# Layer trunk with gated heads, stick-breaking attention and squared-ReLU MLP

A Trainium2 kernel in raw Bass, and a series of changes to it. Each change is traced through the code, then its result is given.

The kernel runs `DEPTH` layers in a hardware loop on each engine: normalised tiles are transposed, projected for gated heads and then for stick-breaking heads, projected out, and sent through a squared-ReLU MLP. The sync engine loads weights into four `raw` slots; the activation engine writes a high part, the pool subtracts it to get the low part, and the tensor engine multiplies the parts in three passes. In the stick-breaking phase each pair of heads has 24 units, whose scores use six PSUM banks and whose `sp_`, `sph`, `carry` and `prob` buffers rotate over three slots. All ordering is by hand: each flag is a semaphore raised a fixed number of times per layer, and `level` turns layer and position into the count to wait for. Phases are separated by `phase_end` and `phase_start`.

## The inputs

The reference program's inputs, by name, type and shape:

~~~text
x: float32 [1, 1024, 1024]
attn_norm_g: float32 [2, 1024]
w_in: float32 [2, 1024, 3600]
conv_w: float32 [2, 4, 1024]
conv_b: float32 [2, 1024]
b_igate: float32 [2, 8]
b_fgate: float32 [2, 8]
q_norm_g: float32 [2, 64]
k_norm_g: float32 [2, 64]
out_norm_g: float32 [2, 1024]
w_out: float32 [2, 1024, 1024]
mlp_norm_g: float32 [2, 1024]
w_up: float32 [2, 1024, 4096]
w_down: float32 [2, 4096, 1024]
~~~

## The kernel

This version passes the check below. Parts that the changes do not touch are left out, as marked.

~~~python
from contextlib import ExitStack
import concourse.bass as bass
from concourse import mybir
F32 = mybir.dt.float32
F32R = mybir.dt.float32r
BF16 = mybir.dt.bfloat16
I32 = mybir.dt.int32
ALU = mybir.AluOpType
ACT = mybir.ActivationFunctionType
AX = mybir.AxisListType
P = 128
EPS = 1e-6
NO_SIGN = 0x7FFFFFFF
MASKED = -float(2 ** 100)
def trunk(nc, x, attn_norm_g, w_in, conv_w, conv_b, b_igate, b_fgate, q_norm_g, k_norm_g,
          out_norm_g, w_out, mlp_norm_g, w_up, w_down, out):
    _, SEQ, D = x.shape
    DEPTH = w_in.shape[0]
    HD = q_norm_g.shape[1]
    NH = b_igate.shape[1]
    DH = NH * HD
    FF = w_up.shape[2]
    CW = conv_w.shape[1]
    TT = SEQ // P
    KT = D // P
    NPAIR = NH // 2
    HALF = 512
    SLOTS = 4
    GROUP = 2
    NG = FF // (GROUP * P)
    O_SB = 4 * DH + 2 * NH
    CH = NH * TT
    VW = HD + 1
    QSC = float(HD) ** -0.5
    SBLK = HALF // P
    assert SEQ == 2 * HALF and KT == 8 and TT == 8 and CH == 64 and HD == 64
    OUT_USES = KT // SLOTS
    STICK_SLOTS = 3
# ... lines 39 to 41 left out
    resid_d = nc.dram_tensor("resid_scratch", (SEQ, D), F32, kind="Internal").ap()
    rows_d = nc.dram_tensor("rows_scratch", (CH, P + 1), F32, kind="Internal").ap()
# ... lines 44 to 47 left out
    with ctx:
        def sb(stack, name, shape, dt=F32):
            return stack.enter_context(nc.sbuf_tensor(name, shape, dt))
        def sem(name):
            return ctx.enter_context(nc.semaphore(name))
# ... lines 53 to 73 left out
        psum = [ctx.enter_context(nc.psum_tensor(f"bank{i}", [P, 512], F32)) for i in range(8)]
# ... lines 75 to 103 left out
        with ExitStack() as s:
# ... lines 105 to 107 left out
            rs = sb(s, "rs", [P, HALF])
            sp_ = sb(s, "sp", [P, 3, HALF])
            sph = sb(s, "sph", [P, 3, 2, HALF], F32R)
            carry = sb(s, "carry", [P, 3, HALF])
# ... lines 112 to 116 left out
        with ExitStack() as s:
            hid = sb(s, "hid", [P, 2, 2, GROUP, SEQ], F32R)
            h1 = sb(s, "h1", [P, 2, HALF])
            h2 = sb(s, "h2", [P, 2, HALF])
        const_done = sem("const_done")
        x_loaded = [sem(f"x_loaded{t}") for t in range(TT)]
        raw_loaded = [sem(f"raw_loaded{s}") for s in range(SLOTS)]
        hi_done = [sem(f"hi_done{s}") for s in range(SLOTS)]
        lo_done = [sem(f"lo_done{s}") for s in range(SLOTS)]
        phase_done = {e: sem(f"phase_done_{e}") for e in ("pe", "act", "dve", "pool", "sp")}
        small_loaded = sem("small_loaded")
        gain_loaded = sem("gain_loaded")
        resid_stored = sem("resid_stored")
        out_stored = sem("out_stored")
        rows_stored = sem("rows_stored")
        nm_loaded = sem("nm_loaded")
        wg_loaded = sem("wg_loaded")
        rt_loaded = [sem(f"rt_loaded{i}") for i in range(2)]
        steps = {e.engine: sem(f"steps_{i}") for i, e in enumerate((nc.tensor, nc.scalar, nc.vector, nc.gpsimd, nc.sync))}
        ready = {}
        def flag(name, per_layer):
            ready[name] = (sem(name), per_layer)
        def level(name, l, n):
            s, per = ready[name]
            return l * per + n
        def raise_(ins, name):
            ins.then_inc(ready[name][0], 1)
        def await_(eng, name, l, n):
            eng.wait_ge(ready[name][0], level(name, l, n))
        NT = 3 * TT
        NU = 2 * (SBLK + 2 * SBLK)
        NH4 = 2 * 2
        flag("tile_ready", NT)
        flag("scale_ready", 2 * TT)
        flag("tile_turned", 2 * NT)
        flag("turn_hi", 2 * NT)
        flag("turn_lo", 2 * NT)
        flag("out_psum", 2 * TT)
        flag("resid_new", TT)
        flag("small_pe", 1)
        flag("wg_hi", 1)
        flag("wg_lo", 1)
        flag("gate_pe", 5)
        flag("gate_dve", 5)
        flag("gate_act", 2)
        flag("m_proj", 8 * NPAIR)
        flag("m_evac", 8 * NPAIR)
        flag("m_conv", 2 * NPAIR)
        flag("m_esig", 2 * NPAIR)
        flag("m_qk", 2 * NPAIR)
        flag("m_args", 2 * NPAIR)
        flag("m_masked", NPAIR)
        flag("m_exp", 2 * NPAIR)
# ... lines 170 to 182 left out
        flag("s_sq", 4 * NPAIR)
        flag("s_sum", 4 * NPAIR)
        flag("s_rs", 4 * NPAIR)
        flag("s_qk", 4 * NPAIR)
        flag("s_v", 2 * NPAIR)
        flag("u_z", NU * NPAIR)
# ... lines 189 to 193 left out
        flag("u_carry", NU * NPAIR)
        flag("u_e", NU * NPAIR)
        flag("u_prob", NU * NPAIR)
        flag("u_av", NU * NPAIR)
        flag("y_sq", NH4 * NPAIR)
        flag("y_ms", NH4 * NPAIR)
        flag("y_rs", NH4 * NPAIR)
        flag("y_done", NH4 * NPAIR)
        UPS = 2 * GROUP
# ... lines 203 to 208 left out
        flag("down_add", 2 * TT * NG)
        PHASES = 6
        def part(eng):
            eng.sem_inc(steps[eng.engine], 1)
        def phase_end(eng, name):
            part(eng)
            eng.drain().then_inc(phase_done[name], 1)
        def phase_start(eng, l, n, *others):
            for o in others:
                eng.wait_ge(phase_done[o], l * PHASES + n)
            part(eng)
        def raw_k(s):
            return raw[:, s].rearrange("p (k n) -> p k n", k=KT)
        def spl_k(s, h):
            return spl[:, s, h].rearrange("p (k n) -> p k n", k=KT)
        def use(l, s, n):
            return l * uses_layer[s] + n
        use_m = [0] * SLOTS
        use_s = uses_m
        use_out = [uses_m[s] + uses_s[s] for s in range(SLOTS)]
        use_mlp = [use_out[s] + OUT_USES for s in range(SLOTS)]
        units = [(j, b, k) for j in range(2) for b in range(2) for k in reversed(range(SBLK * (b + 1)))]
        assert len(units) == NU
        E_BANKS = (0, 1, 2, 3, 6, 7)
        def span(n):
            _, b, k = units[n]
            diag = k >= SBLK * b
            c0 = (k - SBLK * b) * P if diag else 0
            return c0, c0 + P if diag else 0, diag
        def top(n):
            _, b, k = units[n]
            return k == SBLK * (b + 1) - 1
        def y_bank(q):
            return psum[4 + q % 2]
        PASSES = ((0, 0), (0, 1), (1, 0))
        ROW_W, ROW_B, ROW_Q, ROW_K = 0, CW * KT, (CW + 1) * KT, (CW + 1) * KT + 1
        N_SMALL = ROW_K + 1
        SMALL_DMAS = 8
        block = ctx.enter_context(nc.Block())
        @block.sync
        def _(sp):
            for t in range(TT):
                sp.dma_start(resid[:, t], xin_v[:, t]).then_inc(x_loaded[t], 16)
            def load(s, l, n, dst, src):
                sp.wait_ge(lo_done[s], use(l, s, n))
                part(sp)
                sp.dma_start(dst, src).then_inc(raw_loaded[s], 16)
            with sp.Fori(0, DEPTH) as l:
                w_in_v = w_in[l].rearrange("(k p) n -> p k n", p=P)
                w_up_v = w_up[l].rearrange("(k p) n -> p k n", p=P)
                with sp.Fori(0, NPAIR) as hp:
                    for s in range(SLOTS):
                        load(s, l, use_m[s] + hp, raw_k(s), w_in_v[:, :, bass.ds(s * DH + hp * P, P)])
                load(3, l, use_out[3], raw[:, 3], w_out[l, 3 * P:4 * P, :])
                with sp.Fori(0, NPAIR) as hp:
                    for s in range(STICK_SLOTS):
                        load(s, l, use_s[s] + hp, raw_k(s), w_in_v[:, :, bass.ds(O_SB + s * DH + hp * P, P)])
                for s in range(STICK_SLOTS):
                    load(s, l, use_out[s], raw[:, s], w_out[l, s * P:(s + 1) * P, :])
                for s in range(SLOTS):
                    load(s, l, use_out[s] + 1, raw[:, s], w_out[l, (SLOTS + s) * P:(SLOTS + s + 1) * P, :])
                phase_start(sp, l, 4, "pe", "act", "dve", "pool")
                sp.wait_ge(resid_stored, l * 16 + 16)
                for t in range(TT):
                    if t >= 2:
                        await_(sp, "resid_new", l, t - 1)
                    sp.dma_start(rtile[:, t % 2], resid_v[:, t]).then_inc(rt_loaded[t % 2], 16)
                with sp.Fori(0, NG) as g:
                    for s in range(GROUP):
                        load(s, l, use_mlp[s] + g, raw_k(s), w_up_v[:, :, bass.ds((g * GROUP + s) * P, P)])
                    for s in range(GROUP):
                        load(GROUP + s, l, use_mlp[GROUP + s] + g, raw[:, GROUP + s],
                             w_down[l, bass.ds((g * GROUP + s) * P, P), :])
            phase_start(sp, DEPTH - 1, PHASES, "dve")
            sp.dma_start(out_v, resid[:]).then_inc(out_stored, 16)
            sp.wait_ge(out_stored, 16)
        @block.tensor
        def _(pe):
            def turn(l, n):
                await_(pe, "tile_ready", l, n + 1)
                for b in range(2):
                    i = 2 * n + b
                    if i >= 4:
                        await_(pe, "turn_lo", l, i - 3)
                    for k in range(4):
                        ins = pe.transpose(psum[i % 4][:, k * P:(k + 1) * P],
                                           turned[:, n % 2, (4 * b + k) * P:(4 * b + k + 1) * P], ident[:])
                    raise_(ins, "tile_turned")
            def project_f(l, s, n, banks, done):
                pe.wait_ge(lo_done[s], use(l, s, n) + 1)
                for h in range(2):
                    for k in range(KT):
                        for i, (a, b) in enumerate(PASSES):
                            ins = pe.matmul(psum[banks[h]][:], spl_k(s, a)[:, k, :],
                                            act_t[:, b, k, h * HALF:(h + 1) * HALF],
                                            start=(k == 0 and i == 0), stop=(k == KT - 1 and i == 2))
                    raise_(ins, done)
            def project_t(l, slots, n, place, done, per_bank):
                for s in slots:
                    pe.wait_ge(lo_done[s], use(l, s, n) + 1)
                for t in range(TT):
                    for k in range(KT):
                        for i, (a, b) in enumerate(PASSES):
                            rhs = spl[:, slots[0]:slots[-1] + 1, b, k * P:(k + 1) * P]
                            ins = pe.matmul(place(t), act_t[:, a, k, t * P:(t + 1) * P], rhs,
                                            start=(k == 0 and i == 0), stop=(k == KT - 1 and i == 2))
                    if t % per_bank == per_bank - 1:
                        raise_(ins, done)
            def up(l, g, first=False):
                for i in range(UPS):
                    s, h = i // 2, i % 2
                    if h == 0:
                        pe.wait_ge(lo_done[s], use(l, s, use_mlp[s] + g) + 1)
                    if not first:
                        await_(pe, "square", l, UPS * g + i + 1 - UPS)
                    for k in range(KT):
                        for q, (a, b) in enumerate(PASSES):
                            ins = pe.matmul(psum[i][:], spl_k(s, a)[:, k, :], act_t[:, b, k, h * HALF:(h + 1) * HALF],
                                            start=(k == 0 and q == 0), stop=(k == KT - 1 and q == 2))
                    raise_(ins, "up_psum")
            def down(l, g, buf, first=False):
                for s in range(GROUP):
                    pe.wait_ge(lo_done[GROUP + s], use(l, GROUP + s, use_mlp[GROUP + s] + g) + 1)
                for i in range(2 * TT):
                    t, h = i // 2, i % 2
                    if i == 0:
                        await_(pe, "hid_lo", l, UPS * g + UPS)
                    if not (first and i < 4):
                        await_(pe, "down_add", l, 2 * TT * g + i - 3)
                    for k in range(GROUP):
                        for q, (a, b) in enumerate(PASSES):
                            ins = pe.matmul(psum[4 + i % 4][:], hid[:, buf, a, k, t * P:(t + 1) * P],
                                            spl[:, GROUP + k, b, h * HALF:(h + 1) * HALF],
                                            start=(k == 0 and q == 0), stop=(k == GROUP - 1 and q == 2))
                    raise_(ins, "down_psum")
            pe.wait_ge(const_done, 1)
            with pe.Fori(0, DEPTH) as l:
                phase_start(pe, l, 0, "act", "dve")
                pe.wait_ge(small_loaded, (l + 1) * (16 * SMALL_DMAS))
                part(pe)
                raise_(pe.transpose(psum[7][:, 0:N_SMALL], small_rows[0:N_SMALL, :], ident[0:N_SMALL, 0:N_SMALL]), "small_pe")
                for t in range(TT):
# ... lines 351 to 360 left out
                raise_(ins, "gate_pe")
                await_(pe, "gate_dve", l, 2)
                pe.matmul(psum[1][0:CH, 0:P], glog[:].rearrange("p t h -> p (t h)"), tri_f[:], start=True, stop=True)
                raise_(pe.matmul(psum[2][0:CH, 0:P], gi[:].rearrange("p t h -> p (t h)"), ident[:],
                                 start=True, stop=True), "gate_pe")
                await_(pe, "gate_dve", l, 3)
                part(pe)
                pe.matmul(psum[3][0:1, 0:CH], brow[:, P - 1:P], ident[0:CH, 0:CH], start=True, stop=True)
                raise_(pe.matmul(psum[3][0:1, CH:2 * CH], cmax[:, 1, 64 + P - 1:64 + P], ident[0:CH, 0:CH],
                                 start=True, stop=True), "gate_pe")
                await_(pe, "gate_dve", l, 4)
                part(pe)
                raise_(pe.matmul(psum[4][0:CH, 0:1], mprev[:, :], ident[0:1, 0:1], start=True, stop=True), "gate_pe")
                await_(pe, "gate_dve", l, 5)
                part(pe)
                pe.transpose(psum[5][:, 0:CH], arow[:], ident[0:CH, 0:CH])
                raise_(pe.transpose(psum[5][:, CH:2 * CH], frow[:], ident[0:CH, 0:CH]), "gate_pe")
# ... lines 378 to 420 left out
                phase_start(pe, l, 3, "act", "dve", "pool")
                with pe.Fori(0, NPAIR) as hp:
                    await_(pe, "u_prob", l, hp * NU)
                    project_f(l, 0, use_s[0] + hp, (0, 1), "s_proj")
                    project_f(l, 1, use_s[1] + hp, (2, 3), "s_proj")
                    await_(pe, "y_done", l, hp * NH4)
                    project_t(l, (2,), use_s[2] + hp, lambda t: psum[4 + t // 4][:, (t % 4) * P:(t % 4 + 1) * P], "s_proj", 4)
                    for n in range(4):
                        await_(pe, "s_sq", l, 4 * hp + n + 1)
                        await_(pe, "s_rs", l, 4 * hp + max(n - 1, 0))
                        raise_(pe.matmul(psum[6 + n % 2][:], head_ones[:], sq[:], start=True, stop=True), "s_sum")
                    await_(pe, "s_qk", l, 4 * hp + 4)
                    await_(pe, "s_v", l, 2 * hp + 2)
                    def scores(n):
                        j, b, k = units[n]
                        c0, c1, diag = span(n)
                        hs = slice(j * HD, (j + 1) * HD)
                        await_(pe, "u_prob", l, NU * hp + max(n + 1 - len(E_BANKS), 0))
                        e = psum[E_BANKS[n % len(E_BANKS)]]
                        ins = pe.matmul(e[:, c0:HALF], qkt[hs, 1, k * P:(k + 1) * P], qkt[hs, 0, b * HALF + c0:(b + 1) * HALF],
                                        start=True, stop=False, skip_group_check=True)
                        if diag:
                            ins = pe.matmul(e[:, c0:c1], ident_b[:], after_mask[:], start=False, stop=False, skip_group_check=True)
                        raise_(ins, "u_z")
                    def exponents(n):
                        c0, c1, diag = span(n)
                        e = psum[E_BANKS[n % len(E_BANKS)]]
                        await_(pe, "u_lo", l, NU * hp + n + 1)
                        for h in range(2):
                            ins = pe.matmul(e[:, c0:HALF], suffix[:], sph[:, n % 3, h, c0:HALF], start=False,
                                            stop=(h == 1 and c1 == HALF), skip_group_check=True)
                        if c1 < HALF:
                            await_(pe, "u_carry", l, NU * hp + n)
                            ins = pe.matmul(e[:, c1:HALF], minus_ones[:], carry[:, n % 3, c1:HALF], start=False,
                                            stop=True, skip_group_check=True)
                        raise_(ins, "u_e")
                    def values(n):
                        j, b, k = units[n]
                        c0, c1, diag = span(n)
                        await_(pe, "u_prob", l, NU * hp + n + 1)
                        if top(n) and 2 * j + b >= 2:
                            await_(pe, "y_done", l, NH4 * hp + 2 * j + b - 1)
                        y = y_bank(2 * j + b)
                        for q in range(c0 // P, SBLK):
                            ins = pe.matmul(y[:, q * HD:(q + 1) * HD], prob[:, n % 3, q * P:(q + 1) * P],
                                            vs[:, k, j * HD:(j + 1) * HD], start=top(n), stop=(k == 0), skip_group_check=True)
                        raise_(ins, "u_av")
                    for n in range(NU + 4):
                        if 0 <= n - 3 < NU:
                            exponents(n - 3)
                        if n < NU:
                            scores(n)
                        if 0 <= n - 4 < NU:
                            values(n - 4)
                phase_end(pe, "pe")
                phase_start(pe, l, 4, "act", "dve")
                for t in range(TT):
                    turn(l, TT + t)
                for s in range(SLOTS):
                    pe.wait_ge(lo_done[s], use(l, s, use_out[s]) + 2)
                await_(pe, "turn_lo", l, 4 * TT)
                for t in range(TT):
                    for h in range(2):
                        if t >= 2:
                            await_(pe, "resid_new", l, t - 1)
                        bank = psum[4 + 2 * (t % 2) + h]
                        for k in range(KT):
                            w = spl if k < SLOTS else wo_more
                            for i, (a, b) in enumerate(PASSES):
# ... lines 490 to 509 left out
        def _(act):
            def hi(s, l, n, dst):
                act.wait_ge(raw_loaded[s], (use(l, s, n) + 1) * 16)
                act.activation(dst, raw[:, s], ACT.Copy).then_inc(hi_done[s], 1)
            def turn_hi(l, n):
                t = n % TT
                for b in range(2):
                    await_(act, "tile_turned", l, 2 * n + b + 1)
                    raise_(act.activation(act_t[:, 0, 4 * b:4 * b + 4, t * P:(t + 1) * P],
                                          psum[(2 * n + b) % 4][:].rearrange("p (k n) -> p k n", k=4), ACT.Copy), "turn_hi")
            def tile_scale(l, n, t):
                if n >= 2:
                    await_(act, "tile_turned", l, 2 * (n - 1))
                act.activation(turned[:, n % 2], resid[:, t], ACT.Square, accum_out=ssq[:, n % 2:n % 2 + 1])
                act.drain()
                act.activation(ssq[:, n % 2:n % 2 + 1], ssq[:, n % 2:n % 2 + 1], ACT.Ln, bias=eps_c[:, 0:1], scale=1.0 / D)
                act.drain()
                raise_(act.activation(rst[:, n % 2:n % 2 + 1], ssq[:, n % 2:n % 2 + 1], ACT.Exp, scale=-0.5), "scale_ready")
            act.preload_act_table_set("natural_log_exp_and_others")
            act.wait_ge(const_done, 1)
            with act.Fori(0, DEPTH) as l:
                phase_start(act, l, 0, "pe", "dve")
# ... lines 532 to 553 left out
                act.dma_start(gain[:], out_norm_g[l].unsqueeze(0).to_broadcast([P, D])).then_inc(gain_loaded, 16)
                await_(act, "gate_dve", l, 1)
                act.activation(gabs[:], gabs[:], ACT.Exp, scale=-1.0)
                act.drain()
                raise_(act.activation(gabs[:], gabs[:], ACT.Ln, bias=1.0), "gate_act")
                await_(act, "gate_dve", l, 5)
                act.dma_start(rows_d, nrow[:]).then_inc(rows_stored, 16)
                await_(act, "gate_pe", l, 5)
# ... lines 562 to 599 left out
                    await_(act, "m_yms", l, hp + 1)
                    act.activation(mss[:], mss[:], ACT.Ln, bias=eps_c[:, 0:1], scale=1.0 / HD)
                    act.drain()
                    raise_(act.activation(mss[:], mss[:], ACT.Exp, scale=-0.5), "m_yrs")
                phase_end(act, "act")
                phase_start(act, l, 3, "pe", "dve")
                with act.Fori(0, NPAIR) as hp:
                    for n in range(4):
                        await_(act, "s_proj", l, 6 * hp + n + 1)
                        await_(act, "s_sum", l, 4 * hp + n)
                        raise_(act.activation(sq[:], psum[n][:], ACT.Square), "s_sq")
                        await_(act, "s_sum", l, 4 * hp + n + 1)
                        await_(act, "s_qk", l, 4 * hp + n)
                        is_q = n < 2
                        act.activation(rs[:], psum[6 + n % 2][:], ACT.Ln, scale=1.0 if is_q else 1.0 / HD,
                                       bias=eps_c[:, 1:2] if is_q else eps_c[:, 0:1])
                        act.drain()
                        raise_(act.activation(rs[:], rs[:], ACT.Exp, scale=-0.5), "s_rs")
                    for b in range(2):
                        await_(act, "s_proj", l, 6 * hp + 5 + b)
                        raise_(act.activation(vs[:, 4 * b:4 * b + 4], psum[4 + b][:].rearrange("p (t n) -> p t n", t=4), ACT.Copy), "s_v")
                    for s in range(STICK_SLOTS):
                        hi(s, l, use_s[s] + hp + 1, spl[:, s, 0])
                    def log_part(n):
                        c0, _, _ = span(n)
                        u = sp_[:, n % 3, c0:HALF]
                        await_(act, "u_abs", l, NU * hp + n + 1)
                        act.activation(u, u, ACT.Exp, scale=-1.0)
                        act.drain()
                        raise_(act.activation(u, u, ACT.Ln, bias=1.0), "u_ln")
                    def hi_part(n):
                        c0, _, _ = span(n)
                        await_(act, "u_sp", l, NU * hp + n + 1)
                        await_(act, "u_e", l, NU * hp + max(n - 2, 0))
                        raise_(act.activation(sph[:, n % 3, 0, c0:HALF], sp_[:, n % 3, c0:HALF], ACT.Copy), "u_hi")
                    def weights(n):
                        c0, _, _ = span(n)
                        await_(act, "u_e", l, NU * hp + n + 1)
                        await_(act, "u_av", l, NU * hp + max(n - 2, 0))
                        raise_(act.activation(prob[:, n % 3, c0:HALF], psum[E_BANKS[n % len(E_BANKS)]][:, c0:HALF], ACT.Exp), "u_prob")
                    def finish(n):
                        j, b, k = units[n]
                        if k:
                            return
                        q = 2 * j + b
                        await_(act, "u_av", l, NU * hp + n + 1)
                        raise_(act.activation(sq[:, 0:SBLK * HD], y_bank(q)[:, 0:SBLK * HD], ACT.Square), "y_sq")
                        await_(act, "y_ms", l, NH4 * hp + q + 1)
                        act.activation(yss[:], yss[:], ACT.Ln, bias=eps_c[:, 0:1], scale=1.0 / HD)
                        act.drain()
                        raise_(act.activation(yss[:], yss[:], ACT.Exp, scale=-0.5), "y_rs")
# ... lines 651 to 661 left out
                for s in range(SLOTS):
                    hi(s, l, use_out[s] + 1, wo_more[:, s, 0])
                for t in range(TT):
                    turn_hi(l, TT + t)
# ... lines 666 to 673 left out
                for s in range(SLOTS):
                    hi(s, l, use_mlp[s], spl[:, s, 0])
                phase_end(act, "act")
                phase_start(act, l, 5, "pe", "dve")
                def hidden(l, g, buf, more):
# ... lines 679 to 688 left out
                    if more:
                        for s in range(GROUP):
                            hi(s, l, use_mlp[s] + g + 1, spl[:, s, 0])
                def next_down(l, g):
                    await_(act, "down_psum", l, 2 * TT * (g + 1))
                    for s in range(GROUP, SLOTS):
                        hi(s, l, use_mlp[s] + g + 1, spl[:, s, 0])
                hidden(l, 0, 0, "first")
                hidden(l, 1, 1, "yes")
# ... lines 698 to 704 left out
                next_down(l, NG - 3)
                hidden(l, NG - 1, 1, None)
                next_down(l, NG - 2)
                phase_end(act, "act")
        @block.gpsimd
        def _(pool):
            def lo(s, l, n, dst):
                pool.wait_ge(hi_done[s], use(l, s, n) + 1)
                pool.tensor_tensor(dst[:, 1], raw[:, s], dst[:, 0].bitcast(F32), ALU.subtract).then_inc(lo_done[s], 1)
            def select(dst, value, op, step):
                pool.memset(dst, value)
                pool.drain()
                pool.affine_select(out=dst, in_=dst, compare_op=op, fill=0.0, base=0, pattern=[[step, P]],
                                   channel_multiplier=-step)
                pool.drain()
            select(ident[:], 1.0, ALU.is_equal, 1)
            select(tri_f[:], 1.0, ALU.is_ge, 1)
            select(minus_ones[:], -1.0, ALU.is_ge, -1)
            pool.tensor_copy(suffix[:], minus_ones[:])
# ... lines 724 to 733 left out
            for j in range(2):
                pool.memset(head_ones[j * HD:(j + 1) * HD, j * HD:(j + 1) * HD], 1.0)
            pool.drain().then_inc(const_done, 1)
            with pool.Fori(0, DEPTH) as l:
                for s in range(SLOTS):
                    lo(s, l, use_m[s], spl[:, s])
                await_(pool, "wg_hi", l, 1)
                raise_(pool.tensor_tensor(wg[:, 1], wg_raw[:], wg[:, 0].bitcast(F32), ALU.subtract), "wg_lo")
                phase_end(pool, "pool")
                phase_end(pool, "pool")
                with pool.Fori(0, NPAIR) as hp:
                    await_(pool, "m_args", l, 2 * hp + 2)
                    part(pool)
                    view = nm[:].rearrange("p c j t -> p (c j) t")[:, :, 0:P]
                    raise_(pool.affine_select(out=view, in_=view, compare_op=ALU.is_ge, fill=MASKED, base=0,
                                              pattern=[[0, 2 * TT], [1, P]], channel_multiplier=-1), "m_masked")
                    for s in range(SLOTS):
                        lo(s, l, use_m[s] + hp + 1, spl[:, s])
                phase_end(pool, "pool")
                phase_start(pool, l, 3, "pe", "dve", "act")
                with pool.Fori(0, NPAIR) as hp:
                    for s in range(STICK_SLOTS):
                        lo(s, l, use_s[s] + hp + 1, spl[:, s])
                    for n in range(NU):
                        c0, c1, diag = span(n)
                        await_(pool, "u_sp", l, NU * hp + n + 1)
                        await_(pool, "u_carry", l, NU * hp + n)
                        await_(pool, "u_e", l, NU * hp + max(n - 1, 0))
                        part(pool)
                        dst, src = carry[:, (n + 1) % 3], carry[:, n % 3]
                        if diag:
                            ins = pool.tensor_copy(dst[:, c0:c1], sp_[:, n % 3, c0:c1])
                        if c1 < HALF:
                            ins = pool.tensor_tensor(dst[:, c1:HALF], src[:, c1:HALF], sp_[:, n % 3, c1:HALF], ALU.add)
                        raise_(ins, "u_carry")
                phase_end(pool, "pool")
                for s in range(SLOTS):
                    lo(s, l, use_out[s] + 1, wo_more[:, s])
                for s in range(SLOTS):
                    lo(s, l, use_mlp[s], spl[:, s])
                phase_end(pool, "pool")
                def hid_lo(l, g, buf, more):
                    for q in range(UPS):
                        await_(pool, "hid_hi", l, UPS * g + q + 1)
                        cols = slice((q % 2) * HALF, (q % 2 + 1) * HALF)
                        raise_(pool.tensor_tensor(hid[:, buf, 1, q // 2, cols], h2[:, q % 2], hid[:, buf, 0, q // 2, cols].bitcast(F32),
                                                  ALU.subtract), "hid_lo")
                    if more:
                        for s in range(GROUP):
                            lo(s, l, use_mlp[s] + g + 1, spl[:, s])
                def next_down(l, g):
                    for s in range(GROUP, SLOTS):
                        lo(s, l, use_mlp[s] + g + 1, spl[:, s])
                hid_lo(l, 0, 0, True)
                hid_lo(l, 1, 1, True)
# ... lines 789 to 800 left out
        def _(dve):
            def turn_lo(l, n):
                t = n % TT
                for b in range(2):
                    await_(dve, "turn_hi", l, 2 * n + b + 1)
                    cells = (slice(None), slice(4 * b, 4 * b + 4), slice(t * P, (t + 1) * P))
                    raise_(dve.tensor_tensor(act_t[:, 1][cells], psum[(2 * n + b) % 4][:].rearrange("p (k n) -> p k n", k=4),
                                             act_t[:, 0][cells].bitcast(F32), ALU.subtract), "turn_lo")
            def normed_tile(l, n, t, scale_no):
                await_(dve, "scale_ready", l, scale_no)
                raise_(dve.scalar_tensor_tensor(out=turned[:, n % 2], in0=resid[:, t], scalar=rst[:, n % 2:n % 2 + 1],
                                                in1=gain[:], op0=ALU.mult, op1=ALU.mult), "tile_ready")
            dve.wait_ge(const_done, 1)
            with dve.Fori(0, DEPTH) as l:
                phase_start(dve, l, 0, "pe", "act")
# ... lines 816 to 832 left out
                gf = gsb[:, :, NH:2 * NH]
                raise_(dve.tensor_scalar(gabs[:].bitcast(I32), gf.bitcast(I32), NO_SIGN, None, ALU.bitwise_and), "gate_dve")
                dve.tensor_copy(gi[:], gsb[:, :, 0:NH])
                await_(dve, "gate_act", l, 1)
                raise_(dve.scalar_tensor_tensor(out=glog[:], in0=gf, scalar=0.0, in1=gabs[:], op0=ALU.min, op1=ALU.subtract), "gate_dve")
                await_(dve, "gate_pe", l, 2)
                dve.tensor_copy(brow[:], psum[1][0:CH, 0:P])
# ... lines 840 to 891 left out
                        def tap(j):
                            return small_cols[:, bass.ds(ROW_W + j * KT + w * NPAIR + hp, 1)]
# ... lines 894 to 966 left out
                with dve.Fori(0, NPAIR) as hp:
                    for n in range(4):
                        await_(dve, "s_rs", l, 4 * hp + n + 1)
                        row = ROW_Q if n < 2 else ROW_K
                        raise_(dve.scalar_tensor_tensor(out=qkt[:, n // 2, (n % 2) * HALF:(n % 2 + 1) * HALF], in0=psum[n][:],
                                                        scalar=small_cols[:, row:row + 1], in1=rs[:], op0=ALU.mult, op1=ALU.mult), "s_qk")
                    def absolute(n):
                        c0, _, _ = span(n)
                        await_(dve, "u_z", l, NU * hp + n + 1)
                        await_(dve, "u_carry", l, NU * hp + max(n - 2, 0))
                        raise_(dve.tensor_scalar(sp_[:, n % 3, c0:HALF].bitcast(I32),
                                                 psum[E_BANKS[n % len(E_BANKS)]][:, c0:HALF].bitcast(I32), NO_SIGN, None,
                                                 ALU.bitwise_and), "u_abs")
                    def softplus(n):
                        c0, _, _ = span(n)
                        await_(dve, "u_ln", l, NU * hp + n + 1)
                        u = sp_[:, n % 3, c0:HALF]
                        raise_(dve.scalar_tensor_tensor(out=u, in0=psum[E_BANKS[n % len(E_BANKS)]][:, c0:HALF], scalar=0.0, in1=u,
                                                        op0=ALU.max, op1=ALU.add), "u_sp")
                    def lo_part(n):
                        c0, _, _ = span(n)
                        await_(dve, "u_hi", l, NU * hp + n + 1)
                        raise_(dve.tensor_tensor(sph[:, n % 3, 1, c0:HALF], sp_[:, n % 3, c0:HALF],
                                                 sph[:, n % 3, 0, c0:HALF].bitcast(F32), ALU.subtract), "u_lo")
                    def finish(n):
                        j, b, k = units[n]
                        if k:
                            return
                        q = 2 * j + b
                        await_(dve, "y_sq", l, NH4 * hp + q + 1)
                        raise_(dve.tensor_reduce(yss[:], sq[:, 0:SBLK * HD].rearrange("p (t d) -> p t d", d=HD), AX.X, ALU.add), "y_ms")
                        await_(dve, "y_rs", l, NH4 * hp + q + 1)
                        raise_(dve.tensor_tensor(resid[:, b * SBLK:(b + 1) * SBLK, bass.ds(DH + hp * P + j * HD, HD)],
                                                 y_bank(q)[:, 0:SBLK * HD].rearrange("p (t d) -> p t d", d=HD),
                                                 yss[:].unsqueeze(2).to_broadcast([P, SBLK, HD]), ALU.mult), "y_done")
# ... lines 1002 to 1035 left out
                def square(l, g, first):
                    for i in range(UPS):
                        await_(dve, "relu", l, UPS * g + i + 1)
                        if not (first and i < 2):
                            await_(dve, "hid_lo", l, UPS * g + i - 1)
                        raise_(dve.scalar_tensor_tensor(out=h2[:, i % 2], in0=psum[i][:], scalar=0.0, in1=h1[:, i % 2],
                                                        op0=ALU.max, op1=ALU.mult), "square")
                def add(l, g):
                    for i in range(2 * TT):
                        await_(dve, "down_psum", l, 2 * TT * g + i + 1)
                        r = resid[:, i // 2, (i % 2) * HALF:(i % 2 + 1) * HALF]
                        raise_(dve.tensor_tensor(r, psum[4 + i % 4][:], r, ALU.add), "down_add")
# ... lines 1048 to 1057 left out
_INS = ["x", "attn_norm_g", "w_in", "conv_w", "conv_b", "b_igate", "b_fgate", "q_norm_g", "k_norm_g", "out_norm_g",
        "w_out", "mlp_norm_g", "w_up", "w_down"]
def kernel(**inputs):
# ... lines 1061 to 1065 left out
    for name in _INS:
        a = np.ascontiguousarray(inputs[name])
        arrays[f"in_{name}"] = a
        args.append(nc.dram_tensor(f"in_{name}", a.shape, mybir.dt.from_np(a.dtype), kind="ExternalInput").ap())
    out = nc.dram_tensor("out_x", inputs["x"].shape, F32, kind="ExternalOutput").ap()
# ... lines 1071 to 1074 left out
~~~

## The check

Each version is built for the chip and then run in the instruction-level simulator with its race detector on. The run must end, and the outputs must be finite and agree with the reference within bounds. A version can fail by a data race (a PSUM bank conflict among them), a semaphore race, a deadlock, NaN or inf, wrong values, a read of memory that it has not written, or a refusal by the build. The simulator fills memory that was never written with NaN and refuses most reads of bytes that still belong to an earlier tile.

## Change 1, to the kernel above

~~~diff
--- before.py
+++ after.py
@@ -435,7 +435,8 @@
                         j, b, k = units[n]
                         c0, c1, diag = span(n)
                         hs = slice(j * HD, (j + 1) * HD)
-                        await_(pe, "u_prob", l, NU * hp + max(n + 1 - len(E_BANKS), 0))
+                        if n >= len(E_BANKS):
+                            await_(pe, "u_prob", l, NU * hp + n + 1 - len(E_BANKS))
                         e = psum[E_BANKS[n % len(E_BANKS)]]
                         ins = pe.matmul(e[:, c0:HALF], qkt[hs, 1, k * P:(k + 1) * P], qkt[hs, 0, b * HALF + c0:(b + 1) * HALF],
                                         start=True, stop=False, skip_group_check=True)
@@ -606,10 +607,12 @@
                 with act.Fori(0, NPAIR) as hp:
                     for n in range(4):
                         await_(act, "s_proj", l, 6 * hp + n + 1)
-                        await_(act, "s_sum", l, 4 * hp + n)
+                        if n >= 1:
+                            await_(act, "s_sum", l, 4 * hp + n)
                         raise_(act.activation(sq[:], psum[n][:], ACT.Square), "s_sq")
                         await_(act, "s_sum", l, 4 * hp + n + 1)
-                        await_(act, "s_qk", l, 4 * hp + n)
+                        if n >= 1:
+                            await_(act, "s_qk", l, 4 * hp + n)
                         is_q = n < 2
                         act.activation(rs[:], psum[6 + n % 2][:], ACT.Ln, scale=1.0 if is_q else 1.0 / HD,
                                        bias=eps_c[:, 1:2] if is_q else eps_c[:, 0:1])
~~~

The change skips the `u_prob` wait in `scores` for the first six units of each pair, and the activation engine's `s_sum` and `s_qk` waits at `n` equal to 0. Two things are to be checked: whether each bank in `E_BANKS` has been fully read before `scores` first overwrites it, and whether the previous pair's readers of `sq` and `rs` have finished before both are rewritten.

For `n` from 0 to 5 the skipped wait asked for `NU * hp`. The pair opens with `await_(pe, "u_prob", l, hp * NU)`, the same count on the same engine, so every earlier `weights` has read its bank. After that, `project_f` fills banks 0 to 3 and the `s_sum` matmuls fill 6 and 7. The `s_sq` waits cover the `ACT.Square` reads. `await_(pe, "s_qk", l, 4 * hp + 4)` counts all four vector reads of `psum[n]`, each of which waited for the `s_rs` raised behind the `ACT.Ln` read of `psum[6 + n % 2]`. All six banks are free, and `scores(6)` keeps its wait.

`sq` is read by the `s_sum` matmuls and by the reduction that raises `y_ms`. The skipped `s_sum` level, `4 * hp`, was already awaited by the activation engine at `n` equal to 3 of the previous pair; the `y_ms` wait in `finish` stands. `rs` is read by the `s_qk` operations. Its first rewrite follows `s_sum` at `4 * hp + 1`, whose matmul sits behind the tensor engine's previous `s_qk` wait, also `4 * hp`.

Verdict: it passes the check.

Result: the version passed the check.

## Change 2, to the kernel above

~~~diff
--- before.py
+++ after.py
@@ -134,11 +134,13 @@
         rt_loaded = [sem(f"rt_loaded{i}") for i in range(2)]
         steps = {e.engine: sem(f"steps_{i}") for i, e in enumerate((nc.tensor, nc.scalar, nc.vector, nc.gpsimd, nc.sync))}
         ready = {}
+        from_one = [*lo_done, *phase_done.values()]
         def flag(name, per_layer):
             ready[name] = (sem(name), per_layer)
+            from_one.append(ready[name][0])
         def level(name, l, n):
             s, per = ready[name]
-            return l * per + n
+            return l * per + n + 1
         def raise_(ins, name):
             ins.then_inc(ready[name][0], 1)
         def await_(eng, name, l, n):
@@ -215,7 +217,7 @@
             eng.drain().then_inc(phase_done[name], 1)
         def phase_start(eng, l, n, *others):
             for o in others:
-                eng.wait_ge(phase_done[o], l * PHASES + n)
+                eng.wait_ge(phase_done[o], l * PHASES + n + 1)
             part(eng)
         def raw_k(s):
             return raw[:, s].rearrange("p (k n) -> p k n", k=KT)
@@ -249,8 +251,9 @@
         def _(sp):
             for t in range(TT):
                 sp.dma_start(resid[:, t], xin_v[:, t]).then_inc(x_loaded[t], 16)
+            sp.wait_ge(const_done, 1)
             def load(s, l, n, dst, src):
-                sp.wait_ge(lo_done[s], use(l, s, n))
+                sp.wait_ge(lo_done[s], use(l, s, n) + 1)
                 part(sp)
                 sp.dma_start(dst, src).then_inc(raw_loaded[s], 16)
             with sp.Fori(0, DEPTH) as l:
@@ -295,7 +298,7 @@
                                            turned[:, n % 2, (4 * b + k) * P:(4 * b + k + 1) * P], ident[:])
                     raise_(ins, "tile_turned")
             def project_f(l, s, n, banks, done):
-                pe.wait_ge(lo_done[s], use(l, s, n) + 1)
+                pe.wait_ge(lo_done[s], use(l, s, n) + 2)
                 for h in range(2):
                     for k in range(KT):
                         for i, (a, b) in enumerate(PASSES):
@@ -305,7 +308,7 @@
                     raise_(ins, done)
             def project_t(l, slots, n, place, done, per_bank):
                 for s in slots:
-                    pe.wait_ge(lo_done[s], use(l, s, n) + 1)
+                    pe.wait_ge(lo_done[s], use(l, s, n) + 2)
                 for t in range(TT):
                     for k in range(KT):
                         for i, (a, b) in enumerate(PASSES):
@@ -318,7 +321,7 @@
                 for i in range(UPS):
                     s, h = i // 2, i % 2
                     if h == 0:
-                        pe.wait_ge(lo_done[s], use(l, s, use_mlp[s] + g) + 1)
+                        pe.wait_ge(lo_done[s], use(l, s, use_mlp[s] + g) + 2)
                     if not first:
                         await_(pe, "square", l, UPS * g + i + 1 - UPS)
                     for k in range(KT):
@@ -328,7 +331,7 @@
                     raise_(ins, "up_psum")
             def down(l, g, buf, first=False):
                 for s in range(GROUP):
-                    pe.wait_ge(lo_done[GROUP + s], use(l, GROUP + s, use_mlp[GROUP + s] + g) + 1)
+                    pe.wait_ge(lo_done[GROUP + s], use(l, GROUP + s, use_mlp[GROUP + s] + g) + 2)
                 for i in range(2 * TT):
                     t, h = i // 2, i % 2
                     if i == 0:
@@ -477,7 +480,7 @@
                 for t in range(TT):
                     turn(l, TT + t)
                 for s in range(SLOTS):
-                    pe.wait_ge(lo_done[s], use(l, s, use_out[s]) + 2)
+                    pe.wait_ge(lo_done[s], use(l, s, use_out[s]) + 3)
                 await_(pe, "turn_lo", l, 4 * TT)
                 for t in range(TT):
                     for h in range(2):
@@ -711,6 +714,8 @@
             def lo(s, l, n, dst):
                 pool.wait_ge(hi_done[s], use(l, s, n) + 1)
                 pool.tensor_tensor(dst[:, 1], raw[:, s], dst[:, 0].bitcast(F32), ALU.subtract).then_inc(lo_done[s], 1)
+            for s in from_one:
+                pool.sem_inc(s, 1)
             def select(dst, value, op, step):
                 pool.memset(dst, value)
                 pool.drain()
~~~

The change has the pool increment every semaphore in `from_one` once at its start, raises the printed waits on them by one, and adds a `const_done` wait on the sync engine. Two things are to be checked: whether every wait on a `from_one` semaphore counts the extra increment, and whether the pool's increments are ordered before any other engine raises or waits on those semaphores.

`flag` appends each semaphore while the program is being built, before the pool's block reads `from_one`. Each listed semaphore then receives one increment, outside the layer loop, so its count is 1 plus its raises. `await_` goes through `level`, which adds 1 in every layer. `phase_start` goes to `l * PHASES + n + 1`. On `lo_done`, `load` goes from `use(l, s, n)` to one more, `project_f`, `project_t`, `up` and `down` from `+ 1` to `+ 2`, and the output projection from `+ 2` to `+ 3`. Each of these comparisons admits the same number of real raises as before. `hi_done` and `raw_loaded` are outside the list and keep their levels.

The increments stand first in the pool's stream and wait on nothing. `const_done` is raised later, by a drain in the same stream. The tensor, activation and vector engines each wait for `const_done` before their `Fori`, and the sync engine now does so before its first `load`. Its earlier DMAs raise only `x_loaded`. So no other engine touches a listed semaphore before the pool has incremented it.

Verdict: it passes the check.

Result: the version passed the check.

## Change 3, to the kernel above

~~~diff
--- before.py
+++ after.py
@@ -157,7 +157,7 @@
         flag("wg_hi", 1)
         flag("wg_lo", 1)
         flag("gate_pe", 5)
-        flag("gate_dve", 5)
+        flag("gate_dve", 7)
         flag("gate_act", 2)
         flag("m_proj", 8 * NPAIR)
         flag("m_evac", 8 * NPAIR)
@@ -427,7 +427,8 @@
                     project_t(l, (2,), use_s[2] + hp, lambda t: psum[4 + t // 4][:, (t % 4) * P:(t % 4 + 1) * P], "s_proj", 4)
                     for n in range(4):
                         await_(pe, "s_sq", l, 4 * hp + n + 1)
-                        await_(pe, "s_rs", l, 4 * hp + max(n - 1, 0))
+                        if n >= 2:
+                            await_(pe, "s_rs", l, 4 * hp + n - 1)
                         raise_(pe.matmul(psum[6 + n % 2][:], head_ones[:], sq[:], start=True, stop=True), "s_sum")
                     await_(pe, "s_qk", l, 4 * hp + 4)
                     await_(pe, "s_v", l, 2 * hp + 2)
~~~

The change sets the per-layer count of `gate_dve` to 7 from 5, and skips the tensor engine's `s_rs` wait before the first two `s_sum` matmuls of each pair. Two things are to be checked: whether the previous readers of `psum[6]` and `psum[7]` have finished before those matmuls write, and whether the `gate_dve` raises in each layer match the count `level` multiplies by `l`.

The skipped `s_rs` wait at `n` equal to 0 and 1 asked for `4 * hp`. Banks 6 and 7 were last used by the previous pair's units, and `await_(pe, "u_prob", l, hp * NU)` at the head of the pair requires all of those `weights` reads. The previous pair's `ACT.Ln` reads precede its `s_rs` raises, which its `s_qk` raises need, and the tensor engine waited for four of those. The matmuls write free banks.

In layer 0 `level` returns `n`, and nothing changes. The printed waits reach 5 per layer, the count that `flag` gave; the diff adds no raise. Layer 1 starts with `gate_dve` at 5. The vector engine's `NO_SIGN` operation raises it to 6. The activation engine's `await_(act, "gate_dve", l, 1)` now needs 7 + 1 = 8.

The vector engine's next raise, on `glog`, stands behind `await_(dve, "gate_act", l, 1)`, level 2 + 1 = 3. `gate_act` is 2, and its third raise is the `ACT.Ln` behind the activation engine's wait for 8. Each engine holds the increment that the other needs.

Verdict: it deadlocks.

Result: the version deadlocked.

~~~text
DeadlockException: Deadlock detected!
simulate(): machine quiescent with 15 timeline(s) still parked — deadlock:
  Core 0: DVE waits for ACT, ACT waits for DVE.
  The program has branches, so an instruction said to be still to come may never run.
  Core 0: DVE is stuck at I-5988 (TensorScalarPtr, kernel.py:838): gate_act (Sem152) is 2 and must be >= 3. ACT I-3991 (Activation, kernel.py:559) adds 1 on each pass of its loop, and ACT is stuck in that loop at I-3989; 1 more instruction would add to it.
  Core 0: ACT is stuck at I-3989 (Activation, kernel.py:557): gate_dve (Sem151) is 6 and must be >= 8. DVE I-5981 (TensorScalarPtr, kernel.py:835) adds 1 on each pass of its loop, and DVE is stuck in that loop at I-5988; 4 more instructions would add to it.
[cut]
~~~
